# A change to a kernel

A Trainium2 kernel in raw Bass. Each change is traced through the code before it is run; then its result is given, and at the end why.

## The inputs

From the reference program:

~~~python
D_MODEL = 1024
BATCH = 1
SEQ = 256
DEPTH = 2
HEAD_DIM = 64
BLOCK = 128
LRU_WIDTH = D_MODEL // 2
LRU_BLOCKS = 8
LRU_BLOCK = LRU_WIDTH // LRU_BLOCKS
CONV_WIDTH = 4
LRU_C = 8.0
FOX_HEADS = (D_MODEL // 2) // HEAD_DIM
DIL_HEADS = (D_MODEL // 2) // HEAD_DIM
DIL_PATTERN = ((128, 1), (512, 4), (2048, 16))
SWA_Q_HEADS = (D_MODEL // 2) // HEAD_DIM
SWA_KV_HEADS = 2
SWA_WINDOW = 128
MEM_LEN = 256
XA_HEADS = 4
XA_HEAD_DIM = D_MODEL // XA_HEADS
D_FF = 4 * D_MODEL
ROPE_THETA = 10000.0
EPS = 1e-6
N_EVEN = (DEPTH + 1) // 2
N_ODD = DEPTH // 2
FOX_W = FOX_HEADS * HEAD_DIM
DIL_W = DIL_HEADS * HEAD_DIM
SWA_QW = SWA_Q_HEADS * HEAD_DIM
SWA_KW = SWA_KV_HEADS * HEAD_DIM
AB_IN = 2 * LRU_WIDTH + 3 * FOX_W + FOX_HEADS
AB_MIX = LRU_WIDTH + FOX_W
CD_IN = 3 * DIL_W + SWA_QW + 2 * SWA_KW
CD_MIX = DIL_W + SWA_QW
DEPTH_2 = 1
GRID_W = 64
N_Q_HEADS = 8
N_KV_HEADS = 2
ATTN_WIDTH = N_Q_HEADS * HEAD_DIM
KV_WIDTH = N_KV_HEADS * HEAD_DIM
Q_BLOCK = 128
DN_HEADS = 8
def setup_inputs(seed=0):
    out = dict(first_inputs(seed))
    for name, value in second_inputs(seed + 1).items():
        if name != "x":
            out[name + "_2"] = value
    return out
def setup_inputs(seed=0):
    import zlib
    import numpy as np
    out = dict(_drawn_inputs(seed))
    spreads = {}
    factors = {'lru_b_a': 8.0,
     'lru_b_i': 3.425,
     'cd_sink': 8.0,
     'xa_norm': 3.073,
     'b_ada_2': 5.005,
     'norm1_w_2': 3.358,
     'q_norm_w_2': 8.0,
     'k_norm_w_2': 8.0,
     'dn_norm_w_2': 7.719,
     'norm2_w_2': 3.332}
    for name, (base, spread) in spreads.items():
        noise = np.random.default_rng([zlib.crc32(name.encode()), seed]).standard_normal(out[name].shape)
        drawn = base * np.exp(spread * noise) if base else spread * noise
        out[name] = __import__('jax').numpy.asarray(drawn.astype(out[name].dtype))
    for name, factor in factors.items():
        out[name] = (out[name] * factor).astype(out[name].dtype)
    return out
~~~

## The kernel

This version passes the check below. Parts that the changes do not touch are left out, as marked.

~~~python
import itertools
import math
from contextlib import ExitStack
import numpy as np
import concourse.bass as bass
from concourse import mybir
F32 = mybir.dt.float32
ALU = mybir.AluOpType
ACT = mybir.ActivationFunctionType
AX = mybir.AxisListType
P = 128
S = 256
# ... lines 13 to 19 left out
CAP = 2 * S // NE
EG = P // CAP
NG = NE // EG
# ... lines 23 to 28 left out
NCOL = 0
# ... lines 30 to 37 left out
CONS = {}
NCON = 0
for _name, _n in (("ones", P), ("eps", 1), ("ident", P), ("cum", 2 * P), ("slot", CAP), ("ehd", DC * 16),
                  ("rot2", P), ("cos2", S), ("sin2", S), ("neg", 2 * P), ("rot1", P), ("cos1", S), ("sin1", S), ("m_fox", 2 * S), ("m_dil", 2 * S), ("m_swa", 2 * S)):
    CONS[_name] = (NCON, _n)
    NCON += _n
EARLY = P + 1
def constants():
    c = np.zeros((P, NCON), np.float32)
    def put(name, a):
        at, n = CONS[name]
# ... lines 49 to 51 left out
    put("ident", np.eye(P))
# ... lines 53 to 66 left out
    put("cum", np.stack([s <= t, s >= t], 1))
# ... lines 68 to 135 left out
def program(nc, a, out, plan):
    ctx = ExitStack()
    with ctx:
        def sb(name, n):
            return ctx.enter_context(nc.sbuf_tensor(name, [P, n], F32))
        def sem(name):
            return ctx.enter_context(nc.semaphore(name))
        ring = sb("ring", SLOTS * UNIT)
        xTt, hTt, side = sb("xT", DC * S), sb("hT", DC * S), sb("side", 2080)
        cols, cons, small_w = sb("cols", NCOL), sb("cons", NCON), sb("small_w", 64 + 256 + 128)
        arena, lru_w_, rtp = sb("arena", 13104), sb("lru_w", 1024), sb("root_pairs", 1024)
        more, rt, rs, sml = sb("more", 1280), sb("root", S), sb("rstd", S), sb("sml", 856)
        pb = ctx.enter_context(nc.psum_tensor("pb", [P, 8, 512], F32))
        def view(t, at, *shape):
            v = t[:, at:at + math.prod(shape)]
            if len(shape) == 2:
                return v.rearrange("p (a b) -> p a b", a=shape[0])
            if len(shape) == 3:
                return v.rearrange("p (a b c) -> p a b c", a=shape[0], b=shape[1])
            return v
# ... lines 156 to 158 left out
        def con(name, *shape):
            return view(cons, CONS[name][0], *(shape or (CONS[name][1],)))
        ident, ones, eps = con("ident"), con("ones"), con("eps")
        cum, neg = con("cum", 2, P), con("neg", 2, P)
        ehd = con("ehd", DC, 16)
        LATE, DEAD, LAST = CONS["rot1"][0], CONS["rot2"][0], NCON - UNIT // 2
# ... lines 165 to 204 left out
        d_qg, d_kg = view(cons, LATE, 8, P), view(cons, LATE + 1024, 8, P)
# ... lines 206 to 209 left out
        h2t, xe = (lru_w_, rtp), (view(hTt, 0, 4, 2 * P), view(hTt, 1024, 4, 2 * P))
# ... lines 211 to 245 left out
        def halves_at(i):
            if i == SLOTS + 2:
                return (arena, 8192), (cons, LAST)
# ... lines 249 to 260 left out
        PIECES = (cons, DEAD, 1024), (xTt, 0, 2048), (more, 0, 1024)
        for e in range(NE):
            for j in range(NU):
                i = NU * e + j
                units.append((a["w_experts"][i], D, 512))
                slot_of.append(SLOTS + 3 if i == ONCE else ESLOT[(i - (i > ONCE)) % len(ESLOT)])
        nth = [slot_of[:u + 1].count(slot_of[u]) for u in range(len(units))]
        sga, sgd = view(ring, GSLOT * UNIT, DC, S), view(ring, GSLOT * UNIT + DC * S, DC, S)
        loaded = [sem(f"slot_loaded{i}") for i in range(SLOTS + 4)]
        filled = [sem(f"bank_filled{i}") for i in range(8)]
        freed = [sem(f"bank_freed{i}") for i in range(8)]
        small_w_in, filler_ready = sem("small_weights_loaded"), sem("filler_rows")
        small_in, late_in, lru_w_in = sem("small_loaded"), sem("constants_loaded"), sem("lru_w_loaded")
        x_in, mem_in, out_sent = sem("x_loaded"), sem("mem_loaded"), sem("out_sent")
        hs_ready, raw_x_ready = sem("h_scaled"), sem("first_raw_rows")
        first_part = [sem(f"first_unit_part{i}_loaded") for i in range(3)]
        zq_ready, swapped = sem("queries_scaled"), sem("halves_swapped")
        mw_ready, mh_ready = sem("mixer_weights_summed"), sem("mixer_rows_summed")
        m1_copied, mout_ready = sem("mixer_first_product_copied"), sem("mixer_blocks")
        mv_copied, mv_ready = sem("mixer_value_copied"), sem("mixer_values")
        q1_copied, out_ready, g16_ready = sem("cross_first_product_copied"), sem("cross_blocks"), sem("query_norm_scaled")
        vw_ready, vh_ready, vp_ready, v_ready = sem("value_weights_summed"), sem("memory_summed"), sem("value_copied"), sem("values")
        ws_ready, q_copied, q_ready = sem("weights_and_rows_summed"), sem("first_product_copied"), sem("quarters")
        norm_sq, h_ready = sem("norm_squares"), sem("h_ready")
        sum_ready, raw_ready, raw_act = sem("squares_summed"), sem("raw_rows"), sem("raw_rows_scalar")
        mn_ready = sem("mem_normed")
        pads, uc_ready, gin_ready, gth_ready = sem("pads_zeroed"), sem("u_convolved"), sem("gelu_inner"), sem("gelu_tanh")
        hb_ready, ly_ready, la_ready = sem("half_biases"), sem("lru_exponent"), sem("lru_decay")
        lw_ready, lx_ready, lru_out = sem("lru_ratio"), sem("lru_root"), sem("lru_out")
        sp_abs, sp_exp, f_ready = sem("softplus_abs"), sem("softplus_exp"), sem("forget_cumulated")
        rot_ready = sem("rotated")
        mx_ready, p_ready, pn_ready, pt_ready = sem("row_max"), sem("probs_raw"), sem("probs_scaled"), sem("probs_turned")
        hid_ready = sem("mlp_squared")
        us_ready, ut_ready = sem("up_weights_summed"), sem("up_rows_summed")
        p1_copied, pre_ready = sem("up_first_product_copied"), sem("up_blocks")
        c_tanh, c_ready, ada_ready = sem("c_tanh"), sem("c_silu"), sem("modulation_summed")
        c_stored, c_row_in = sem("c_stored"), sem("c_row_loaded")
        cin_ready, cv_ready, cvt_ready, cvs_ready = sem("conv_in"), sem("convolved"), sem("conv_tanh"), sem("conv_silu")
        l2_sq, l2_ready = sem("head_squares"), sem("head_normed")
        ba_th, g_ready, gc_ready, gx_ready = sem("beta_tanh"), sem("log_decay"), sem("cumulated"), sem("decay_rate")
        dd_ready, dec_ready, er_ready = sem("decay_diff"), sem("decay_exp"), sem("decay_row_exp")
        kg_ready, kd_ready, ekd_ready, ekx_ready = sem("decayed_kq"), sem("decayed_k_rows"), sem("tile_decay"), sem("tile_exp")
        dn_ready, dzt_ready = sem("delta_gated"), sem("dz_tanh")
        mg_ready = sem("merged")
        rt_mx, rt_e, aff_ready = sem("router_max"), sem("router_exp"), sem("affinity")
# ... lines 306 to 311 stand in the diff
        dve_step, act_step = sem("dve_step"), sem("act_step")
        blocks_out, blocks_in, inv_out = sem("blocks_stored"), sem("blocks_loaded"), sem("inverses_stored")
        tc_in, tt_in, t64_in = sem("small_inverses_loaded"), sem("diagonals_loaded"), sem("wide_inverses_loaded")
        one_ready, tt_zero, t64_zero, solved = sem("identity"), sem("diagonals_zeroed"), sem("wide_zeroed"), sem("solved")
        inv_ready, s_zero = sem("head_roots_inverted"), sem("states_zeroed")
        blk_d, inv_d, invT_d = (nc.dram_tensor(name, (P, NB * NB), F32).ap() for name in ("blocks", "inverses", "inverses_turned"))
        c_d = nc.dram_tensor("c_silu_row", (P, DC), F32).ap()
        block = ctx.enter_context(nc.Block())
        fillings = {}
        marks = [0] * 8
        taken = [0] * 8
        unit_read = {}
        STAGES = [("fox", 8), ("xa0", 4), ("dil", 8), ("swa", 8), ("xa1", 4), ("gqa", 8)]
        HEADS = dict(STAGES)
        FIRST_HEAD = {}
        for _s, _h in STAGES:
            FIRST_HEAD[_s] = sum(HEADS[s] for s in FIRST_HEAD)
        CAUSAL = {"fox": "m_fox", "dil": "m_dil", "swa": "m_swa"}
        FOX = [("fox", p) for p in range(4)]
        CD = [(stage, p) for stage in ("dil", "swa") for p in range(4)]
        WIDE = ("xa0", "xa1")
        FINISHED = (0, 1, 2, 3, 6, 7, 4, 5)
        HALF = (slice(0, 4), slice(4, 8))
        TOK = (slice(0, P), slice(P, S))
        FEAT = (slice(0, S), slice(S, 2 * S))
        product_done, down_unit, value_unit, up_unit = {}, {}, {}, {}
        cross_unit, mixer_unit = {}, {}
        MIXER = ("kc", "vc", "qd")
        FIVE, THREE = ("k", "v0", "v1", "q0", "q1"), ("k", "q0", "q1")
        SUMS_OF_UP = {1: ("s1", "s3", "s2", "s4")}
        def sum_count(layer, i, which):
            return 4 * (7 * layer + i - 1) + SUMS_OF_UP.get(i, ("s1", "s2", "s3", "s4")).index(which) + 1
        def weight_sums(layer, which, n):
            return 4 * (5 * layer + FIVE.index(which)) + n
        def blocks_out_of(layer, which, n):
            return 2 * (3 * layer + THREE.index(which)) + n
        def block_of(layer, which):
            rows_ = kT if which == "k" else qT
            at_ = 4 * (which != "q0")
            return [rows_[:, at_ + 2 * f:at_ + 2 * f + 2, TOK[t]] for t in range(TT) for f in range(2)]
        ROTATED = [qT[:, 0:2, :], qT[:, 2:4, :], kT[:, 0:2, :], kT[:, 2:4, :], qT[:, 4:6, :], qT[:, 6:8, :], kT[:, 4:6, :]]
        def mixer_block(which):
            at_ = 4 if which == "kc" else 8
            return [zr[:, at_ + 2 * f:at_ + 2 * f + 2, TOK[t]] for t in range(TT) for f in range(2)]
        def hid_count(layer, i):
# ... lines 357 to 370 left out
        def copied(eng, *names):
            for name in names:
                b, _, use = fillings[name]
                eng.wait_ge(freed[b], use)
# ... lines 375 to 384 left out
        def _(pe):
            at, bank, hs = [0], [0], [0]
            def fill(name, b=None):
                if b is None:
                    b = bank[0]
                    bank[0] = (b + 1) % 4
                if taken[b]:
                    pe.wait_ge(freed[b], taken[b])
                taken[b] += 1
                fillings[name] = (b, None, taken[b])
                return pb[:, b, :]
            def mark(ins, name, complete=True, u=None):
                b, _, use = fillings[name]
                marks[b] += 1
                ins.then_inc(filled[b], 1)
                if complete:
                    fillings[name] = (b, marks[b], use)
                if u is not None:
                    unit_read[u] = (b, marks[b])
# ... lines 404 to 411 left out
            def mm(o, l, r, st, sp):
                return nc.tensor.matmul(o, l, r, start=st, stop=sp)
# ... lines 414 to 431 left out
            def raw_columns(tag, norm_tag):
                n = FOLDED.index(norm_tag)
                def ready(i):
                    if norm_tag == "cd":
                        pe.wait_ge(raw_act, 4 + i + 1)
                    elif i % 2 == 0:
# ... lines 438 to 493 left out
            def between_fox(h, part):
# ... lines 495 to 500 left out
                elif h < 6:
                    copied(pe, f"o{2 * (h - 4)}")
                    project(h, part)
                elif h + part == 7:
# ... lines 505 to 522 left out
            def paired(items, ready, between, lead, values):
                def scores(item):
# ... lines 525 to 529 left out
                    for qb in range(2):
# ... lines 531 to 535 left out
                        if stage == "fox":
                            for e in range(2):
                                at_ = HD * e + 2 * p + e
                                pick = ident[half(e), at_:at_ + 1].broadcast_to([HD, P])
# ... lines 540 to 542 left out
                def turn(item):
                    for e in range(2):
# ... lines 545 to 547 left out
                        for kb, qb in ((0, 0), (0, 1), (1, 1)):
                            c = kb * P + qb * P
                            last = nc.tensor.transpose(ps[:, c:c + P], pr2[:, n % 4, qb, kb * P:(kb + 1) * P], ident)
# ... lines 551 to 587 left out
            def attention(stage, ready, between=None):
# ... lines 589 to 592 left out
                    return [gv[:, kb, HD * (h // 4):HD * (h // 4) + HD]]
                def turn(h):
                    n = h0 + h
                    pe.wait_ge(pn_ready, n + 1)
                    ps = fill(f"t{n}", 6)
                    for kb in range(2):
                        for qb in range(2):
                            c = kb * S + qb * P
                            last = nc.tensor.transpose(ps[:, c:c + P], pr[:, n % 2, qb, kb * P:(kb + 1) * P], ident)
                    mark(last, f"t{n}")
                held = [None]
                def weigh(h):
                    n = h0 + h
                    copied(pe, f"t{n}")
                    if wide or h % 2 == 0:
                        held[0] = fill(f"o{n}", 7)
                    ps = held[0]
                    for j in range(2 if wide else 1):
                        o = ps[:, j * S:(j + 1) * S] if wide else ps[half(h), 0:S]
                        mm(o, values(h, 0)[j], pT[:, n % 2, 0:S], True, False)
                        last = mm(o, values(h, 1)[j], pT[:, n % 2, S:2 * S], False, True)
                    if wide or h % 2:
                        mark(last, f"o{n if wide else n - 1}")
                if not wide:
                    ready()
                    head_scores(stage, 0)
                    head_scores(stage, 1)
                for h in range(heads):
                    if stage == "gqa":
                        n = 3 + h // 2
                        gates(n, 2 * (h % 2), 4, 2 + n % 2)
                        if h == 0:
                            gates(n, 1, 4)
                    if between is not None:
                        between(h, 0)
                    turn(h)
                    if wide and h == 0:
                        ready()
                    if h + 2 < heads:
                        head_scores(stage, h + 2)
                    if stage == "gqa" and h:
                        gates(3 + h // 2, 2 * (h % 2) + 1, 4)
                    if between is not None:
                        between(h, 1)
                    weigh(h)
# ... lines 638 to 647 stand in the diff
                        copied(pe, f"xe{e // EG}1")
                    w, u = take()
                    rows_ = P * (e // EG % 2) + CAP * (e % EG)
                    for k in range(2):
                        for q in range(4):
                            i = 4 * k + q
                            if u == NDENSE + ONCE:
                                part = w[0][:, 512 * i:512 * i + 512] if i < 2 else w[1][:, 512 * i - 1024:512 * i - 512] if i < 6 \
                                    else w[2][:, 512 * i - 3072:512 * i - 2560]
                            else:
                                part = w[k][:, 512 * q:512 * q + 512]
                            last = mm(ps[quad(q), :], xe[m // 2][:, 2 * (m % 2) + k, rows_:rows_ + CAP], part,
                                      m == 0 and k == 0, m == 3 and k == 1)
                    mark(last, f"gu{e}", m == 3, u)
            def turn_gates(e):
                pe.wait_ge(PG_ready, e + 1)
                ps = fill(f"pg{e}", 2)
                for t in range(TT):
                    last = nc.tensor.transpose(ps[:, t * P:(t + 1) * P], Pq[:, e % 2, t * P:(t + 1) * P], ident)
                mark(last, f"pg{e}")
            def turn_hidden(e):
                pe.wait_ge(hg_ready, e + 1)
                ps = fill(f"ht{e}", 2)
                for c in range(2):
                    last = nc.tensor.transpose(ps[:, c * P:(c + 1) * P], hg[:, e % 2, c * P:(c + 1) * P], ident)
                mark(last, f"ht{e}")
            def down(e):
                copied(pe, f"ht{e}")
                ps = fill(f"dn{e}", 3)
                for m in range(2):
                    w, u = take()
                    for i in range(4):
                        f = 4 * m + i
                        part = w[i // 2].rearrange("p (f q n) -> p f q n", f=2, q=4)[:, i % 2]
                        if u == len(units) - 1:
                            pe.wait_ge(last_part[i], 16)
                        for q in range(4):
                            last = mm(ps[quad(q), 0:S], hgT[:, e % 2, f % 2, (f // 2) * CAP:(f // 2 + 1) * CAP], part[:, q, :],
                                      f == 0, f == 7)
                    mark(last, f"dn{e}", m == 1, u)
            def combine(e):
                copied(pe, f"dn{e}", f"pg{e}")
                for q in range(4):
                    for c in range(2):
                        last = nc.tensor.matmul(pb[:, 4 + q, c * S:(c + 1) * S], yq[quad(q), e % 2, c * P:(c + 1) * P],
# ... lines 693 to 695 left out
            def begin_sums():
                for q in range(4):
                    for c in range(2):
                        nc.tensor.matmul(pb[:, 4 + q, c * S:(c + 1) * S], ident, xT[:, 2 * q + c, :], start=c == 0, stop=False,
                                         skip_group_check=True)
                ps = fill("gt2_rows", 3)
                for q in range(4):
                    for c in range(2):
                        last = mm(ps[quad(q), c * P:(c + 1) * P], modc[:, 40 + 2 * q + c:41 + 2 * q + c].broadcast_to([P, CAP]), ident,
# ... lines 705 to 727 left out
            for i in range(20):
                nc.tensor.matmul(pb[:, 3, 0:P], epsm, epsm, start=True, stop=True)
# ... lines 730 to 758 left out
            def cross_columns(layer, which, banks, middle=None):
# ... lines 760 to 769 left out
                for x in "1567423":
# ... lines 771 to 791 left out
                    product_done["cross", layer, which, x] = (banks[b], marks[banks[b]])
                    if x == "6" and middle is not None:
                        middle()
            def cross(layer):
# ... lines 796 to 798 left out
                for i in range(2):
# ... lines 800 to 808 left out
                    for n, (j, l, r, sums, weights) in enumerate((((0, 0), "11", "11", 0, 0), ((3, 1), "12", "21", 0, 0),
# ... lines 810 to 822 left out
                        product_done["value", layer, i, n] = (pv_bank := fillings[f"pv{layer}_{i}_{j[0]}"][0], marks[pv_bank])
# ... lines 824 to 840 left out
            def up_columns(layer, i, ready):
# ... lines 842 to 851 left out
                for x in "1567423":
# ... lines 853 to 873 left out
                    product_done["up", layer, i, x] = (banks[b], marks[banks[b]])
            def mlp(layer):
# ... lines 876 to 881 left out
                for i in range(8):
# ... lines 883 to 895 left out
                    for n in order:
# ... lines 897 to 907 left out
                        if n >= 2 or g == 3:
                            mark(last, f"pq{layer}_{side_}_{j[0]}", g == 3, u if n == order[-1] else None)
                            product_done[layer, i, n] = (pq_bank := fillings[f"pq{layer}_{side_}_{j[0]}"][0], marks[pq_bank])
                    if i in (5, 7):
                        for f in (2, 3, 0, 1):
                            ps = fill(f"dn{layer}_{i // 4 - (i == 5)}_{f}", f)
                            for t in range(TT):
                                pe.wait_ge(q_ready, 8 * layer + 4 * (i == 7) + (4, 1, 3, 2)[2 * (f // 2) + t])
                                last = nc.tensor.transpose(ps[:, TOK[t]], quarters[2 * t + f // 2][:, (f % 2) * P:(f % 2 + 1) * P], ident)
# ... lines 917 to 920 left out
            def mixer_columns(which, banks, middle=None):
# ... lines 922 to 930 left out
                for x in "1567423":
# ... lines 932 to 952 left out
                    product_done["mixer", which, x] = (banks[b], marks[banks[b]])
                    if x == "7" and middle is not None:
                        middle()
            def mixer_rows():
# ... lines 957 to 966 left out
                for n, (x, (b, side_), l, r, weights) in enumerate(products):
# ... lines 968 to 975 left out
                    product_done["mixer", "vc", x] = (b, marks[b])
# ... lines 977 to 1034 left out
            for t in range(TT):
                for d in range(2):
                    mm(ps[:, 16 * t + 8 * d:16 * t + 8 * d + 8], cum[:, d, :], gl[:, t, 8 * d:8 * d + 8], True, True)
# ... lines 1038 to 1045 left out
            def head_spread(tag, order, inverse, count, b=None):
                pe.wait_ge(inv_ready, count)
                for r in order:
                    ps = fill(f"{tag}{r}", None if b is None else b + r)
                    for j in range(2):
                        c = 2 * (2 * r + j)
                        for i in range(2):
                            last = mm(ps[half(i), j * S:(j + 1) * S], ident[0:16, c + i:c + i + 1].broadcast_to([16, HD]),
# ... lines 1054 to 1061 left out
            def triangle(h):
# ... lines 1063 to 1070 left out
                for d in range(2):
                    for t in range(TT):
                        j = 2 * d + t
                        last = mm(ps[:, j * P:(j + 1) * P],
                                  gl[:, t, 8 * d + h:8 * d + h + 1].broadcast_to([P, P]), cum[:, d, :], True, True)
# ... lines 1076 to 1101 left out
            def turn_tokens(i, t, b):
                ps = fill(f"tok{i}{t}", b)
                for c in range(4):
                    last = nc.tensor.transpose(ps[:, c * P:(c + 1) * P], cv[:, 4 + 4 * i + c, t * P:(t + 1) * P], ident)
                mark(last, f"tok{i}{t}")
            pe.wait_ge(cvs_ready, 3)
            def one(b, rows_, at, n, l, r):
                return mm(pb[rows_, b, at:at + n], l, r, True, True)
# ... lines 1110 to 1225 left out
                    head_sums("on", [(c, osq[:, c, :], 8 + c // 2) for c in range(4)], 5)
                if b == 1:
                    head_spread("on", range(2), rs[0:16, :], 3, 5)
            pe.wait_ge(dn_ready, 2)
            w, u = take()
            for b in range(4):
                ps = fill(f"du{b}")
                for j in range(2):
                    for k in range(4):
                        last = mm(ps[:, j * S:(j + 1) * S], w[:, k, (2 * b + j) * P:(2 * b + j + 1) * P], dnT[:, k, :], k == 0, k == 3)
                mark(last, f"du{b}", u=u if b == 3 else None)
            columns("wo0_", sga, ready=lambda k: pe.wait_ge(mg_ready, k // 2 + 1))
            ready = chunk_wait(h_ready)
            def route(chunks):
                if chunks[0] == 0:
                    fill("router", 4)
                for k in chunks:
                    ready(k)
                    for t in range(TT):
                        nc.tensor.matmul(pb[:, 4, 16 * t:16 * t + 16], hT[:, k, TOK[t]], w_rt[:, k, :],
                                         start=k == 0 and t == 0, stop=k == DC - 1, skip_group_check=True)
            def token_sums(k):
                for t in range(TT):
                    last = nc.tensor.matmul(pb[:, 4, 32 + t:33 + t], sq[:, k, TOK[t]], ones[:, 0:1],
                                            start=False, stop=k == DC - 1, skip_group_check=True)
                return last
            columns("wo1_", sga, middle=lambda: route(range(0, 4)))
            route(range(4, 6))
            pe.wait_ge(sum_ready, len(SUMMED) + 1)
            token_sums(0)
            route(range(6, 8))
            pe.wait_ge(norm_sq, 8 * NORMS.index("n2") + 8)
            token_sums(6)
            mark(token_sums(7), "router")
            for t in range(TT):
                for i in range(2):
                    ps = fill(f"h2_{t}{i}")
                    for c in range(4):
                        last = nc.tensor.transpose(ps[:, c * P:(c + 1) * P], hT[:, 4 * i + c, t * P:(t + 1) * P], ident)
                    mark(last, f"h2_{t}{i}")
            pe.wait_ge(aff_ready, 1)
            ps = fill("affT")
            for t in range(TT):
                last = nc.tensor.transpose(ps[0:NE, t * P:(t + 1) * P], aff[:, t, :], ident)
            mark(last, "affT")
# ... lines 1271 to 1282 stand in the diff
                for c in range(4):
# ... lines 1284 to 1289 stand in the diff
                gate_up(e, (lambda: gather(0, 1, 2)) if e == 0 else None)
                if e % 4 < 2 and e < 10:
                    gather(1 + e // 4, e % 4, 2)
                turn_gates(e)
                turn_hidden(e)
                down(e)
                combine(e)
        def full(eng, name):
            b, m, _ = fillings[name]
            eng.wait_ge(filled[b], m)
            return pb[:, b, :], freed[b]
        def pairs(ps):
            return ps.rearrange("p (a b) -> p a b", a=2)
        def fours(ps):
            return ps.rearrange("p (a b) -> p a b", a=4)
        @block.sync
        def _(sp):
            def row_blocks(t, d, b):
                return t[64 * d + 16 * b:64 * d + 16 * b + 16, :].rearrange("n (i c) -> i n c", i=NB)
            def store_blocks():
                copied(sp, "kk6", "kk7")
                for d in range(2):
                    for b in range(4):
                        sp.dma_start(row_blocks(blk_d, d, b), d_LT[rows_of(b), d, :, rows_of(b)]).then_inc(blocks_out, 16)
                sp.wait_ge(blocks_out, 128)
                sp.dma_start(s_A[0:HD, :], blk_d[0:HD, :]).then_inc(blocks_in, 16)
                sp.dma_start(s_L[HD:P, :], blk_d[HD:P, :]).then_inc(blocks_in, 16)
            def load_inverses():
                sp.wait_ge(solved, 1)
                sp.dma_start(inv_d, s_R).then_inc(inv_out, 16)
                sp.dma_start(invT_d, s_RT).then_inc(inv_out, 16)
                sp.wait_ge(inv_out, 32)
                for b in range(4):
                    sp.dma_start(Tc[rows_of(b), :, :], row_blocks((inv_d, invT_d)[b % 2], b % 2, b)).then_inc(tc_in, 16)
                sp.wait_ge(tt_zero, 1)
                for d in range(2):
                    for b in range(4):
                        sp.dma_start(d_TT[rows_of(b), d, :, rows_of(b)], row_blocks((invT_d, inv_d)[d], d, b)).then_inc(tt_in, 16)
                sp.wait_ge(t64_zero, 1)
                for b in range(4):
                    sp.dma_start(T64[rows_of(b), :, rows_of(b % 2)], row_blocks((inv_d, invT_d)[b // 2], b // 2, b)).then_inc(t64_in, 16)
            sp.dma_start(xT, a["xT"].rearrange("(c p) t -> p c t", p=P)).then_inc(x_in, 16)
            for u in range(len(units)):
                w, nr, ncol = units[u]
                if u == 2:
                    sp.dma_start(lru_w_[:, :], a["lru_w"]).then_inc(lru_w_in, 16)
                    sp.dma_start(cons[:, EARLY:NCON], a["cons"][:, EARLY:NCON]).then_inc(late_in, 16)
# ... lines 1337 to 1353 left out
                elif before is not None:
                    b, m = unit_read[before]
                    sp.wait_ge(filled[b], m)
# ... lines 1357 to 1376 left out
                elif u < len(units) - 1:
# ... lines 1378 to 1393 left out
        def _(pool):
            pool.wait_ge(lru_out, 4)
            pool.dma_start(memT, a["memT"].rearrange("(c p) t -> p c t", p=P)).then_inc(mem_in, 16)
            b, done = product_done["mixer", "qd", "3"]
            pool.wait_ge(filled[b], done)
# ... lines 1399 to 1406 left out
            pool.wait_ge(filled[b], m)
# ... lines 1408 to 1435 left out
        def _(act):
# ... lines 1437 to 1503 left out
            def attention(stage, out_of, last_copy=None):
# ... lines 1505 to 1518 left out
                for h in range(heads):
# ... lines 1520 to 1524 left out
                    elif h % 2:
# ... lines 1526 to 1528 left out
            act.dma_start(cons[:, 0:EARLY], a["cons"][:, 0:EARLY]).then_inc(small_in, 16)
# ... lines 1530 to 1569 left out
            def first_block(layer, which):
                b, m = product_done["cross", layer, which, "1"]
                act.wait_ge(filled[b], m)
                fn(block_of(layer, which)[1], pairs(pb[:, b, :])[:, 0, :].rearrange("p (f t) -> p f t", f=2), ACT.Copy).then_inc(q1_copied, 1)
            def last_block(layer, which):
                b, _, use = fillings[f"x{which}{layer}_0"]
                act.wait_ge(out_ready, blocks_out_of(layer, which, 2))
                fn(block_of(layer, which)[0], pairs(pb[:, b, :])[:, 0, :].rearrange("p (f t) -> p f t", f=2), ACT.Copy).then_inc(freed[b], 1)
            def cross(layer, added):
# ... lines 1579 to 1586 left out
                for i in range(2):
                    b, m = product_done["value", layer, i, 0]
                    act.wait_ge(filled[b], m)
                    fn(vt[:, 0, 512 * i:512 * i + S], pb[:, b, 0:S], ACT.Copy).then_inc(vp_ready, 1)
# ... lines 1591 to 1594 left out
            def up_squares(layer, i):
                n = 7 * layer + i - 1
                fills = [fillings[f"up{layer}_{i}_{j}"] for j in range(3)]
                def product(x):
                    b, m = product_done["up", layer, i, x]
                    act.wait_ge(filled[b], m)
                def relu(z, src, j=None):
# ... lines 1602 to 1604 left out
                    else:
                        b, _, use = fills[j]
                        ins.then_inc(freed[b], 1)
                        act.wait_ge(freed[b], use)
# ... lines 1609 to 1612 left out
                fn(uz[0], pb[:, fills[0][0], FEAT[0]], ACT.Copy).then_inc(p1_copied, 1)
# ... lines 1614 to 1617 left out
                relu(uz[3], pb[:, fills[0][0], FEAT[0]], 0)
# ... lines 1619 to 1624 left out
            def mlp(layer):
# ... lines 1626 to 1632 left out
                for i in range(2):
                    if i:
                        copied(act, *(f"dn{layer}_0_{f}" for f in range(4)))
                    b, m = product_done[layer, 4 * i + 3, 0]
                    act.wait_ge(filled[b], m)
                    ps = pb[:, b, :]
# ... lines 1639 to 1650 left out
            def first_of_mixer(which, scale):
                b, m = product_done["mixer", which, "1"]
                act.wait_ge(filled[b], m)
                fn(mixer_block(which)[1], pb[:, b, FEAT[0]].rearrange("p (f t) -> p f t", f=2), ACT.Copy, scale=scale).then_inc(m1_copied, 1)
            def last_of_mixer(which, scale):
                b, _, use = fillings[f"cd_{which}0"]
                act.wait_ge(mout_ready, 2 * (MIXER.index(which) // 2) + 2)
                fn(mixer_block(which)[0], pb[:, b, FEAT[0]].rearrange("p (f t) -> p f t", f=2), ACT.Copy, scale=scale).then_inc(freed[b], 1)
# ... lines 1659 to 1670 left out
            b, m = product_done["mixer", "vc", "1"]
            act.wait_ge(filled[b], m)
            fn(vt[:, 0, FEAT[0]], pb[:, b, FEAT[0]], ACT.Copy).then_inc(mv_copied, 1)
# ... lines 1674 to 1745 left out
                    fn(dzt[:, 2 * i:2 * i + 2, :], pairs(ps), ACT.Tanh, scale=0.5).then_inc(dzt_ready, 1)
            head_root("qn", QROOT, 1.0 / HD)
            gates(0)
            silu_tanh(2)
            gates(1)
            gates(2)
            attention("gqa", lambda c: gaT[:, c, :])
            def block_cols(ps):
                return ps.rearrange("p (n x) -> p n x", n=16)
            for g in (0, 1):
                copy(f"X5_{g}", Xc[rows_of(g ^ 1), :, :], lambda ps: block_cols(ps[rows_of(g ^ 1), :]))
            for t in range(TT):
                copy(f"tok0{t}", ktok[:, t, :])
            for t in range(TT):
                copy(f"tok1{t}", vtok[:, t, :], scale=0.5)
            act.wait_ge(t64_zero, 1)
            copy("T5_1", T64[rows_of(1), :, 0:NB], lambda ps: block_cols(ps[rows_of(1), :]), -1.0)
            for g in (0, 1):
                copy(f"TT5_{g}", d_TT[rows_of(g ^ 1), 1 - g % 2, :, rows_of(g)], lambda ps: block_cols(ps[rows_of(g ^ 1), :]), -1.0)
            for e in range(2):
                copy(f"X6_{e}0", X6c[HD:P, 8 * e:8 * e + 8, :], lambda ps: ps[HD:P, :].rearrange("p (n x) -> p n x", n=8))
            for e in range(2):
                copy(f"TT6_{e}0", d_TT[0:HD, 0, 8 * e:8 * e + 8, HD:P],
                     lambda ps: ps[0:HD, :].rearrange("p (n x) -> p n x", n=8), -1.0)
            gates(7)
            act.wait_ge(s_zero, 1)
            for e in range(2):
                copy(f"st{e}", d_S[half(e), e, :, :], lambda ps: ps[half(e), :].rearrange("p (n x) -> p n x", n=8))
            for b in range(2):
                for e in range(2):
                    copy(f"do{e}{b}", d_o[half(e), 2 * b:2 * b + 2, :], lambda ps: pairs(ps[half(e), :]))
            for r in range(2):
                copied(act, f"do0{r}", f"do1{r}")
                head_squares(osq[:, 2 * r:2 * r + 2, :], d_o[:, 2 * r:2 * r + 2, :])
            head_root("on", rt[0:16, :], 1.0 / HD)
            squares(xT, residual("wo"))
            ps, _ = full(act, "router")
            fn(root_tok, ps[:, 32:34], ACT.Sqrt, scale=1.0 / D, bias=eps).then_inc(rt_root, 1)
            fn(warm, eps, ACT.Exp)
            act.wait_ge(rt_mx, 1)
            for t in range(TT):
                ins = fn(aff[:, t, :], logits[:, t, :], ACT.Exp, bias=nmx[:, 0, t:t + 1],
                         accum_out=raff[:, t:t + 1])
            ins.then_inc(rt_e, 1)
            for t in range(TT):
# ... lines 1791 to 1799 stand in the diff
            gathered(0, 0)
            for e in range(NE):
                ps, _ = full(act, f"gu{e}")
                fn(tg[:, e % 2, :], ps[:, 0:S], ACT.Tanh, scale=0.5).then_inc(eth_ready, 1)
                if e % 4 < 2 and e < 10:
                    gathered(1 + e // 4, e % 4)
                copy(f"pg{e}", PGq[:, e % 2, :], lambda ps: ps[:, 0:S])
                copy(f"ht{e}", hgT[:, e % 2, :, :], lambda ps: ps[:, 0:S].rearrange("p (c n) -> p c n", c=2))
            for i in (1, 3):
                ps, _ = full(act, f"sum{i}")
                fn(hT[:, 2 * i:2 * i + 2, :], pairs(ps), ACT.Copy).then_inc(fin_act, 1)
        @block.vector
        def _(dve):
            V = nc.vector
            steps = [0]
            def link(ins):
                steps[0] += 1
                ins.then_inc(dve_step, 1)
                dve.wait_ge(dve_step, steps[0])
            def invert(tag):
                copied(dve, f"norm_{tag}")
                link(V.reciprocal(rs[:, :], rt[:, :]))
            def by_rstd(n):
                return rs[:, :].unsqueeze(1).broadcast_to([P, n, S])
            def norm(tag, gain, dst=None, signal=None):
                invert(tag)
                for c in range(DC):
                    V.scalar_tensor_tensor((hT if dst is None else dst)[:, c, :], xT[:, c, :], gain(c), rs[:, :],
                                           ALU.mult, ALU.mult).then_inc(h_ready if signal is None else signal, 1)
            def shifted_norm(tag, gain):
                invert(tag)
                for c in range(DC):
                    V.scalar_tensor_tensor(hT[:, c, :], xT[:, c, :], gain[:, c:c + 1], rs[:, :], ALU.mult, ALU.mult
                                           ).then_inc(hs_ready, 1)
            def add(tag, gain=None):
                for i in range(4):
                    name = f"{tag}{i // 2}_{i % 2}"
                    ps, free = full(dve, name)
                    V.tensor_tensor(xT[:, 2 * i:2 * i + 2, :], xT[:, 2 * i:2 * i + 2, :], pairs(ps), ALU.add).then_inc(free, 1)
                    if gain is not None:
                        copied(dve, name)
                        V.tensor_scalar(raw(2 * i), xT[:, 2 * i, :], gain(2 * i), None, ALU.mult).then_inc(raw_ready, 1)
            def sum_pairs(tag):
                base = 8 * NORMS.index(tag)
                for i in range(1, 4):
# ... lines 1845 to 2029 left out
            def after_product(layer, which, x):
                if which[0] == "v":
                    b, done = product_done["value", layer, int(which[1]), (0, 4, 6, 1, 2, 3, 5)["1432567".index(x)]]
                else:
                    b, done = product_done["cross", layer, which, x]
                dve.wait_ge(filled[b], done)
                return b
            def weight_sum(layer, which, n):
# ... lines 2038 to 2050 left out
                elif n == 2:
                    ins = V.tensor_tensor(vw[1], w22, vw[0], ALU.subtract)
                elif n == 3:
# ... lines 2054 to 2057 left out
            def row_sum(layer, which, n):
# ... lines 2059 to 2067 left out
                elif n == 2:
                    ins = V.tensor_tensor(vh[1], vh[0], h11, ALU.subtract)
                elif n == 3:
# ... lines 2071 to 2074 left out
            def product_of(b, side_):
                return pb[:, b, FEAT[side_]].rearrange("p (f t) -> p f t", f=2)
            def block_22(layer, which):
# ... lines 2078 to 2081 left out
                V.tensor_tensor(c21, c12, product_of(b, 1), ALU.add).then_inc(freed[b], 1)
# ... lines 2083 to 2091 left out
            def block_12(layer, which):
                b = after_product(layer, which, "3")
                c12 = block_of(layer, which)[1]
                V.tensor_tensor(c12, c12, product_of(b, 0), ALU.add).then_inc(freed[b], 1)
            def collect_values(layer, i):
                banks = [fillings[f"pv{layer}_{i}_{j}"][0] for j in range(4)]
                p = [pb[:, b, :] for b in banks]
                c11, c12, c21, c22 = (vt[:, t, 512 * i + S * f:512 * i + S * (f + 1)] for t in range(TT) for f in range(2))
                dve.wait_ge(vp_ready, 2 * layer + i + 1)
                for n in (4, 5, 6):
                    b, done = product_done["value", layer, i, n]
                    dve.wait_ge(filled[b], done)
# ... lines 2104 to 2111 left out
                for j, b in enumerate(banks):
                    V.memset(spare[:, j:j + 1], 0.0).then_inc(freed[b], 1)
# ... lines 2114 to 2130 left out
            def up_product(layer, i, x):
                b, m = product_done["up", layer, i, x]
                dve.wait_ge(filled[b], m)
                return pb[:, b, FEAT[x in "47"]]
            def up_sum(layer, i, which):
# ... lines 2136 to 2143 left out
                elif which == "s2":
# ... lines 2145 to 2148 left out
                elif which == "s3":
# ... lines 2150 to 2155 left out
            def up_row_sum(layer, j):
# ... lines 2157 to 2160 left out
                elif j == 1:
# ... lines 2162 to 2164 left out
                elif j == 2:
# ... lines 2166 to 2239 left out
            def prepare(layer, i):
# ... lines 2241 to 2243 left out
                def used(n):
                    if i:
                        b, m = product_done[layer, i - 1, n]
                        dve.wait_ge(filled[b], m)
# ... lines 2248 to 2272 left out
            def collect(layer, i):
                banks = [fillings[f"pq{layer}_{i}_{j}"][0] for j in range(4)]
                ps = [pb[:, b, :] for b in banks]
                def product(n):
                    b, m = product_done[layer, 4 * i + 3, n]
                    dve.wait_ge(filled[b], m)
# ... lines 2279 to 2289 left out
                for j, b in enumerate(banks):
                    V.memset(spare[:, j:j + 1], 0.0).then_inc(freed[b], 1)
# ... lines 2292 to 2318 left out
            def after_mixer(which, x):
                b, done = product_done["mixer", which, x]
                dve.wait_ge(filled[b], done)
                return b
            def mixer_sum(which, n):
# ... lines 2324 to 2335 left out
                elif n == 2:
                    ins = V.tensor_tensor(mw[1], w22, mw[0], ALU.subtract)
                elif n == 3:
# ... lines 2339 to 2342 left out
            def mixer_row_sum(n):
# ... lines 2344 to 2349 left out
                elif n == 2:
                    ins = V.tensor_tensor(mh[1], mh[0], h11, ALU.subtract)
                elif n == 3:
# ... lines 2353 to 2361 left out
            def mixer_product(b, side_):
                return pb[:, b, FEAT[side_]].rearrange("p (f t) -> p f t", f=2)
            def mixer_22(which, scale):
# ... lines 2365 to 2368 left out
                V.scalar_tensor_tensor(c21, mixer_product(b, 1), scale, c12, ALU.mult, ALU.add).then_inc(freed[b], 1)
# ... lines 2370 to 2378 left out
            def mixer_12(which, scale):
                b = after_mixer(which, "3")
                c12 = mixer_block(which)[1]
                V.scalar_tensor_tensor(c12, mixer_product(b, 0), scale, c12, ALU.mult, ALU.add).then_inc(freed[b], 1)
            def mixer_values():
                p = [pb[:, b, :] for b in range(4)]
# ... lines 2385 to 2396 left out
                for b in range(4):
                    V.memset(spare[:, b:b + 1], 0.0).then_inc(freed[b], 1)
# ... lines 2399 to 2674 left out
            for e0, n in ((0, EG), (EG, NE - EG)):
# ... lines 2676 to 2686 left out
            for c in range(4):
                ins = V.tensor_scalar(xe[1][:, c, 0:P], ps[:, c * P:(c + 1) * P], modc[:, 28 + c:29 + c], None, ALU.add)
# ... lines 2689 to 2708 left out
def kernel(**inputs):
# ... lines 2710 to 2739 left out
    arrays = {
        "xT": np.ascontiguousarray(a["x"][0].T), "memT": np.ascontiguousarray(a["mem"][0].T),
        "cols": np.ascontiguousarray(np.concatenate([packed[n] for n in COLS], axis=1)),
        "cons": constants(),
# ... lines 2744 to 2772 left out
~~~

## The check

Each version is built for the chip and then run in the instruction-level simulator with its race detector on. The run must end, and the outputs must be finite and agree with the reference within bounds. A version can fail by a data race, a semaphore race, a deadlock, NaN or inf, wrong values, a read of memory that it has not written, or a refusal by the build. The simulator fills memory that was never written with NaN and refuses most reads of bytes that still belong to an earlier tile.

## Change 1, to the kernel above

~~~diff
--- before.py
+++ after.py
@@ -306,6 +306,7 @@
         raw_n1_ready, dk_scaled = sem("raw_rows_and_shift"), sem("dk_scaled")
         rt_root, sh_ready = sem("token_root"), sem("shift_times_router")
         sel_ready, P_ready, PG_ready = sem("selection"), sem("one_hot"), sem("one_hot_gated")
+        xe_half = sem("first_half_of_rows")
         eth_ready, eg_ready, hg_ready = sem("expert_tanh"), sem("expert_gate"), sem("expert_hidden")
         fin_dve, fin_act = sem("result_chunks_vector"), sem("result_chunks_scalar")
         last_part = [sem(f"last_unit_part{i}_loaded") for i in range(4)]
@@ -638,10 +639,14 @@
             def quad(q):
                 return slice(CAP * q, CAP * q + CAP)
             def gate_up(e, between=None):
-                if e % EG == 0:
+                if e == 0:
+                    pe.wait_ge(xe_half, 1)
+                elif e % EG == 0:
                     copied(pe, f"xe{e // EG}0")
                 ps = fill(f"gu{e}", e % 2)
                 for m in range(4):
+                    if e == 0 and m == 1:
+                        copied(pe, "xe00")
                     if m == 2 and between is not None:
                         between()
                     if m == 2 and e % EG == 0:
@@ -1271,12 +1276,18 @@
             for q in range(4):
                 fill(f"sum{q}", 4 + q)
             begin_sums()
+            def keep_busy(n):
+                for _ in range(n):
+                    mm(pb[:, 1, 0:S], ident, view(cons, CONS["cum"][0], S), True, True)
+            pe.wait_ge(freed[1], taken[1])
+            keep_busy(4)
             pe.wait_ge(sel_ready, 1)
             ps = fill("selT")
             for t in range(TT):
                 last = nc.tensor.transpose(ps[:, 16 * t:16 * t + 16], rw[2][:, t * P:(t + 1) * P], ident[0:NE, 0:NE])
             mark(last, "selT")
             copied(pe, "h2_00", "h2_01", "h2_10", "h2_11")
+            keep_busy(2)
             def gather(g, i, b=None):
                 ps = fill(f"xe{g}{i}", b)
                 pe.wait_ge(P_ready, 1 if g == 0 else 2)
@@ -1284,6 +1295,9 @@
                     for t in range(TT):
                         last = mm(ps[:, c * P:(c + 1) * P], h2t[t][:, (4 * i + c) * P:(4 * i + c + 1) * P],
                                   Ph[:, t, g * P:(g + 1) * P], t == 0, t == 1)
+                    if g == i == 0 and c == 1:
+                        mark(last, "xe00", False)
+                        product_done["xe00"] = (fillings["xe00"][0], marks[fillings["xe00"][0]])
                 mark(last, f"xe{g}{i}")
             gather(0, 0, 3)
             for e in range(NE):
@@ -1791,9 +1805,17 @@
                 for i in range(2):
                     copy(f"h2_{t}{i}", h2t[t][:, 512 * i:512 * (i + 1)], scale=rstd_tok[:, t:t + 1])
             def gathered(g, i):
-                ps, free = full(act, f"xe{g}{i}")
+                if g == i == 0:
+                    b, m = product_done["xe00"]
+                    act.wait_ge(filled[b], m)
+                    ps, free = pb[:, b, :], freed[b]
+                else:
+                    ps, free = full(act, f"xe{g}{i}")
                 for c in range(4):
                     k = 4 * i + c
+                    if g == i == 0 and c == 2:
+                        ins.then_inc(xe_half, 1)
+                        full(act, "xe00")
                     ins = fn(xe[i][:, c, g % 2 * P:(g % 2 + 1) * P], ps[:, c * P:(c + 1) * P], ACT.Identity, bias=modc[:, 24 + k:25 + k])
                 ins.then_inc(free, 1)
             copy("gt2_rows", rs[:, :], lambda ps: ps[:, 0:S])
~~~

### Trace

**Step 1. Hunks in order.**
- Hunk 1 adds the semaphore `xe_half`.
- Hunk 2, in `gate_up`: for e == 0 the opening wait becomes `pe.wait_ge(xe_half, 1)`, and `copied(pe, "xe00")` moves to m == 1. It touches `xe[0]`, `freed[3]` and bank 0.
- Hunk 3 adds `keep_busy`, unmarked matmuls into `pb[:, 1, 0:S]` from `ident` and `cum`. Four come after a wait on `freed[1]`, two after selT is marked and the h2 copies are awaited.
- Hunk 4 adds a partial mark on `filled[3]` in `gather(0, 0, 3)` after c == 1, and records `product_done["xe00"]`.
- Hunk 5 makes the scalar `gathered(0, 0)` wait for the partial mark, read columns 0 to 255 of bank 3, increment `xe_half`, wait for the full mark, then finish.

**Step 2. Semaphore budget.** The core has 256, of which some are reserved. The printed declarations give about 118 named ones, 16 for the banks, and SLOTS + 4 for the slots. One more fits for any modest SLOTS.

**Step 3. Counts on bank 3.** Let `marks[3]` be M before `gather(0, 0, 3)`.
- c = 0 issues two matmuls, t = 0 and t = 1. c = 1 issues two more, then `mark(last, "xe00", False)` makes the count M+1, and `product_done["xe00"] = (3, M+1)`. `mark` with `complete` False leaves the tuple at (3, None, use).
- c = 2 and c = 3 follow, and the final mark sets (3, M+2, use).
- The tensor block's body is built before the scalar block's, so both entries exist when `gathered` reads them. The two increments sit on different instructions.

Later fills of bank 3 take their counts from `marks`, so `dn0` starts from M+3 and nothing shifts. These counts agree.

**Step 4. Scalar side, by hand.** It waits `filled[3] >= M+1`.
- c = 0 writes `xe[0][:, 0, 0:128]`; c = 1 writes `xe[0][:, 1, 0:128]`.
- At c = 2, `ins` is still the c = 1 instruction, so `ins.then_inc(xe_half, 1)` signals the second chunk. `full(act, "xe00")` then waits for M+2.
- c = 2 and c = 3 run, and the last increments `freed[3]`.

Does `xe_half` also cover c = 0? The Trainium skill's PSUM page calls the ScalarE queue strict FIFO, and the increment fires on the later instruction's completion, so chunk 0 is covered.

**Step 5. Consumer.** In `gate_up(0)`, m = 0 reads `xe[0][:, 2 * 0 + k, 0:32]`, which is chunks 0 and 1: exactly the pair behind `xe_half`. m = 1 reads chunks 2 and 3, after `copied(pe, "xe00")`. m = 2 runs `gather(0, 1, 2)` and then waits for `xe01`, as before. For e = 4, 8 and 12 the `elif` keeps the old wait (CAP = 32 and EG = 4 if NE is 16). No chunk is read early.

**Step 6. Is there a cycle?** The tensor queue issues all of `gather(0, 0, 3)`, both marks included, before it waits on `xe_half`. The scalar engine needs only those marks. It copies `gt2_rows` just before, and the bank 3 fill already waited for that release. The wait on `freed[1]` now precedes selT. Bank 1's latest use there is an earlier rotating fill, either an `h2_` block or `affT`. The scalar h2 copies follow `rt_mx` and need `rstd_tok`, whose vector code is not printed; it is likely early. No cycle shows.

**Step 7. `keep_busy` operands.** `view(cons, CONS["cum"][0], S)` is 256 columns, the full width of `cum`. The output is [128, 256] fp32, within one bank. `cum` lies below `DEAD = CONS["rot2"][0]`, so the expert piece placed at `DEAD` does not overwrite it. Its bytes come with the `cons[:, EARLY:NCON]` load, and the tensor engine already multiplied by `cum` for the cumulated sums. Both operands are written and legal.

**Step 8. Does `keep_busy` destroy a live bank 1?** The first call follows `pe.wait_ge(freed[1], taken[1])`, so every earlier use is released. The second call comes after `fill("selT")`, which takes the rotating bank and could be bank 1.
- Count from the start bank s of `du0`: four `du` fills, four `wo` fills (two per call by the names in `add`), and four `h2_` fills return to s. `affT` takes s and selT takes s+1. The router, sum and `gt2_rows` fills name their banks.
- Only s = 0 puts selT in bank 1; then `keep_busy(2)` would overwrite selT while it may still be read.

The value of s depends on left-out fills, so this cannot be settled here. It remains a possible race and is not established. After the filler, `gu1` refills bank 1 in tensor order with start=True, so nothing remains of the dummy products.

**Step 9. Bank 3 shared during the gather.** After M+1 the scalar engine reads columns 0 to 255 while the tensor engine may still write 256 to 511.
- Bytes: disjoint, and the start=True at c = 2 clears only status bits, not data, by the PSUM page, so chunks 0 and 1 keep their values.
- Bank: the same page says that a TensorE write and a ScalarE read of one bank and quadrant at once raise a collision even at disjoint columns. Nothing orders c = 2 and c = 3 after the scalar read, so on silicon this is a real hazard.

Does the check hold by byte or by bank? The printed code cannot tell. The split-product sections read halves such as `pb[:, b, FEAT[0]]` on partial marks of the same kind, but whether other writes to those banks are ordered against those reads is left out. This stays the gravest open point.

**Step 10. Old data in `xe[0]`.** It overlays hT. The scalar writes follow M+1, which comes later in tensor order than the `h2_` transposes and the router products that read hT. Matmuls complete in program order, so the earlier signal still covers those reads.

**Step 11. Weighing.** Counts, chunk coverage, operands and progress all close. Two risks remain: the unordered same-bank access in bank 3, a conflict if the detector works by bank, and selT landing in bank 1, which needs s = 0. The riskiest new access is the scalar read of chunks 0 and 1; its bytes are protected by `act.wait_ge(filled[b], m)` with m = M+1, and the reads of chunks 2 and 3 by `full(act, "xe00")`. The forecast is a pass, with a data race as the main alternative.

Verdict before the run: it passes the check (chance of passing: 62 in 100).

### Result

The version failed with a data race.

~~~text
PsumBankConflict: PSUM bank conflict (core 0): Activation READ(pb) and the earlier PE WRITE(pb) both use PSUM bank 3, partitions 0-31, and nothing orders them: the earlier instruction is PE instruction #3880 and engine Activation is only synchronized with PE instructions through #3876.
Prior Instruction I-5099 :  PE Matmult out=[dt.float32@pb_set+1920:[[4096, 128], [1, 128]]] in=[dt.float32@arena_set+10752:[[13104, 128], [1, 128]], dt.float32@root_pairs_set+384:[[1024, 128], [1, 128]]] start_tensor_calc=False stop_tensor_calc=True tile_size=(128, 128) tile_position=(0, 0)  update:S[bank_filled3]++1
Current Instruction I-8206 : ACT Activation wait:S[bank_filled3]>=57 out=[dt.float32@hT_set:[[2048, 128], [1, 128]]] in=[dt.float32@pb_set+1536:[[4096, 128], [1, 128]], dt.float32@sml_set+76:[[856, 128], [1, 1]], 1, 0] func=ActivationFunctionType.Identity 
~~~

## Why change 1 failed

Another version passed the same check. Against the failing version (the hunks that bear on the fault; one other is left out):

~~~diff
--- before.py
+++ after.py
@@ -639,14 +638,12 @@
             def quad(q):
                 return slice(CAP * q, CAP * q + CAP)
             def gate_up(e, between=None):
-                if e == 0:
-                    pe.wait_ge(xe_half, 1)
-                elif e % EG == 0:
+                if e % EG == 0:
                     copied(pe, f"xe{e // EG}0")
                 ps = fill(f"gu{e}", e % 2)
                 for m in range(4):
                     if e == 0 and m == 1:
-                        copied(pe, "xe00")
+                        copied(pe, "xe00_second")
                     if m == 2 and between is not None:
                         between()
                     if m == 2 and e % EG == 0:
@@ -1292,13 +1289,13 @@
                 ps = fill(f"xe{g}{i}", b)
                 pe.wait_ge(P_ready, 1 if g == 0 else 2)
                 for c in range(4):
+                    if g == i == 0 and c == 2:
+                        mark(last, "xe00")
+                        ps = fill("xe00_second", 1)
                     for t in range(TT):
                         last = mm(ps[:, c * P:(c + 1) * P], h2t[t][:, (4 * i + c) * P:(4 * i + c + 1) * P],
                                   Ph[:, t, g * P:(g + 1) * P], t == 0, t == 1)
-                    if g == i == 0 and c == 1:
-                        mark(last, "xe00", False)
-                        product_done["xe00"] = (fillings["xe00"][0], marks[fillings["xe00"][0]])
-                mark(last, f"xe{g}{i}")
+                mark(last, "xe00_second" if g == i == 0 else f"xe{g}{i}")
             gather(0, 0, 3)
             for e in range(NE):
                 gate_up(e, (lambda: gather(0, 1, 2)) if e == 0 else None)
@@ -1805,17 +1802,12 @@
                 for i in range(2):
                     copy(f"h2_{t}{i}", h2t[t][:, 512 * i:512 * (i + 1)], scale=rstd_tok[:, t:t + 1])
             def gathered(g, i):
-                if g == i == 0:
-                    b, m = product_done["xe00"]
-                    act.wait_ge(filled[b], m)
-                    ps, free = pb[:, b, :], freed[b]
-                else:
-                    ps, free = full(act, f"xe{g}{i}")
+                ps, free = full(act, f"xe{g}{i}")
                 for c in range(4):
                     k = 4 * i + c
                     if g == i == 0 and c == 2:
-                        ins.then_inc(xe_half, 1)
-                        full(act, "xe00")
+                        ins.then_inc(free, 1)
+                        ps, free = full(act, "xe00_second")
                     ins = fn(xe[i][:, c, g % 2 * P:(g % 2 + 1) * P], ps[:, c * P:(c + 1) * P], ACT.Identity, bias=modc[:, 24 + k:25 + k])
                 ins.then_inc(free, 1)
             copy("gt2_rows", rs[:, :], lambda ps: ps[:, 0:S])
~~~

The early mark lets ScalarE read PSUM bank 3 while TensorE is still writing it. In `gather(0, 0, 3)`, `mark(last, "xe00", False)` follows the c = 1 products. `act.wait_ge(filled[b], m)` waits only for that mark, the message's `bank_filled3>=57`.

Four matmuls remain, two for c = 2 and two for c = 3, which is the distance from #3876 to #3880. The message's write at offset 1920 is 384 past the read at 1536. So it is the last c = 3 product against the c = 0 copy: different columns, same bank. `full(act, "xe00")` comes two copies too late. In the original kernel it preceded every copy.

The rule is in the message and in the Trainium skill's PSUM page: two engines on one bank and quadrant must be ordered even at disjoint columns.

The repair marks `xe00` complete after c = 1, moves c = 2 and c = 3 to `fill("xe00_second", 1)`, and makes the scalar side wait with `full(act, "xe00_second")`. The consumer waits for both releases. That cures the overlap, since bank 3 receives no more gather writes after its mark.

A chip would be harmed if the accesses coincide: the page reports an execution error and wrong data for colliding readers. This kernel on a chip: not run.

The trace in hindsight. Step 9 found the exact pair and the chip rule, then left it open: "Does the check hold by byte or by bank? The printed code cannot tell." The PSUM page that the step cites guards by bank and quadrant, not by address, so the bank was the unit to assume, and the message shows that the check uses it. Four matmuls follow the partial mark with no wait on the scalar engine, which was visible. Step 11 then called the read's "bytes" protected by the M+1 wait and forecast a pass; that wait orders only chunks 0 and 1, not the bank.

Step 3's "These counts agree" holds for semaphore values, but the agreeing count was the early one.

Step 8's second suspicion, `keep_busy(2)` overwriting selT if it sits in bank 1, is no part of this message. The passing version keeps both `keep_busy` calls, and its simulator pass reported no such conflict on that path; whether a chip agrees is not run.

To carry over. When a change lets a reader start on part of a PSUM bank, check that no other engine's later write to the same bank and quadrant is unordered with that read. Disjoint columns do not help; give the later half its own bank.
